# A change to a kernel

A Trainium2 kernel in raw Bass. Each change is traced through the code before it is run; then its result is given, and at the end why.

## The inputs

From the reference program:

~~~python
D_MODEL = 1024
BATCH = 1
SEQ = 1024
DEPTH = 1
DEC_BATCH = 8
DEC_SEQ = 8
PAST_LEN = 2048
PAGE_SIZE = 128
HEAD_DIM = 64
MIX_WIDTH = D_MODEL
ATT_HEADS = MIX_WIDTH // (2 * HEAD_DIM)
ATT_KV_HEADS = ATT_HEADS // 4
ATT_GROUP = ATT_HEADS // ATT_KV_HEADS
WINDOW = 128
ATT_BLOCK = WINDOW
ATT_Q = ATT_HEADS * HEAD_DIM
ATT_KV = ATT_KV_HEADS * HEAD_DIM
DN_HEADS = 8
DN_DK = HEAD_DIM
DN_DV = HEAD_DIM
DN_WIDTH = DN_HEADS * DN_DV
DN_QKV = 2 * DN_HEADS * DN_DK + DN_WIDTH
CONV_W = 4
DN_CHUNK = 64
IN_WIDTH = ATT_Q + 2 * ATT_KV + DN_QKV + DN_WIDTH + 2 * DN_HEADS
N_KEYS = 128
N_EXPERTS = N_KEYS * N_KEYS
PEER_HEADS = 8
PEER_QDIM = 256
PEER_TOPK = 16
PEER_BLOCK = 256
PLE_DIM = 256
EPS = 1e-6
kernel_name = 'hymba_swa_gdn_peer_step'
~~~

The reference program's inputs, by name, type and shape:

~~~text
x_prompt: float32 [1, 1024, 1024]
x_sample: float32 [8, 8, 1024]
p_prompt: float32 [1, 1, 1024, 256]
p_sample: float32 [1, 8, 8, 256]
cache_swa_k: float32 [1, 8, 128, 2, 64]
cache_swa_v: float32 [1, 8, 128, 2, 64]
state_conv: float32 [1, 8, 3, 1536]
state_delta: float32 [1, 8, 8, 64, 64]
norm_mix: float32 [1, 1024]
w_in: float32 [1, 1024, 2832]
conv_w: float32 [1, 4, 1536]
attn_sinks: float32 [1, 8]
dn_a_log: float32 [1, 8]
dn_dt_bias: float32 [1, 8]
dn_norm: float32 [1, 64]
w_out: float32 [1, 1024, 1024]
norm_ffn: float32 [1, 1024]
peer_wq: float32 [1, 1024, 2048]
peer_keys1: float32 [1, 8, 128, 128]
peer_keys2: float32 [1, 8, 128, 128]
peer_u: float32 [1, 16384, 1024]
peer_v: float32 [1, 16384, 1024]
norm_ple: float32 [1, 1024]
ple_in: float32 [1, 256, 1024]
ple_gate: float32 [1, 1024, 1024]
norm_final: float32 [1024]
~~~

## The kernel

This version passes the check below. Parts that the changes do not touch are left out, as marked.

~~~python
import concourse.bass as bass
from concourse import mybir
from contextlib import ExitStack
F32 = mybir.dt.float32
I32 = mybir.dt.int32
U32 = mybir.dt.uint32
ALU = mybir.AluOpType
ACT = mybir.ActivationFunctionType
AXX = mybir.AxisListType.X
P = 128
D = 1024
KD = D // P
SEQ = 1024
TILES = SEQ // P
DB, DS = 8, 8
NS = DB * DS
ALLT = TILES + 1
HD = 64
AH, KVH, GRP = 8, 2, 4
WIN = 128
DH = 8
PAIRS = DH // 2
DQKV = 3 * DH * HD
CB = DQKV // P
TAPS = 4
C_K, C_V, C_DN = 512, 640, 768
C_Z = C_DN + DQKV
C_AB = C_Z + DH * HD
INW = C_AB + 2 * DH
NK = 128
NEXP = NK * NK
PH, TOPK = 8, 16
# ... lines 33 to 35 left out
FAR = 1e32
LOW = -3e38
LEVELS = (1, 2, 4, 8, 16, 32, 64)
SKEYS = WIN + DS
SLOPE = [-(2.0 ** (-8.0 * (h + 1) / AH)) for h in range(AH)]
def mixer_block(nc, sems, a, out, h_rows):
    with ExitStack() as ctx:
# ... lines 43 to 46 left out
        bank = [ctx.enter_context(nc.psum_tensor(f"mbank{b}", [P, 512], F32)) for b in range(8)]
        w_in = sb("w_in_sb", [P, KD, INW])
        w_flat = w_in[:, :, :].rearrange("p k n -> p (k n)")
        w_out = sb("w_out_sb", [P, KD, D])
        ident = sb("m_ident", [P, P])
# ... lines 52 to 58 left out
        g_mix = sb("g_mix_sb", [P, KD])
        cw = sb("conv_w_sb", [P, TAPS, CB])
        sinks = sb("sinks_sb", [P, AH])
        neg_a = sb("neg_a_sb", [P, DH])
        dtb = sb("dtb_sb", [P, DH])
        dnn = sb("dn_norm_sb", [P, HD])
        dist = sb("att_dist", [P, 2 * WIN])
        dist_old = sb("att_dist_old", [P, WIN])
        dist_s = sb("att_dist_s", [GRP * DS, SKEYS])
        slope_s = sb("att_slope_s", [GRP * DS, KVH])
# ... lines 69 to 73 left out
        aT = sb("aT_sb", [P, KD, P])
        attT = sb("att_T", [P, 4, P])
        cin = sb("cin_sb", [P, CB, TAPS - 1 + P])
# ... lines 77 to 79 left out
        kT = sb("kT_sb", [P, 2 * P])
        kv = sb("kv_sb", [P, 2, P])
        v_old = sb("v_old_sb", [P, P])
        zs = sb("zs_sb", [P, 512])
        ab_raw = sb("ab_raw_sb", [P, 2 * DH])
        sc = sb("att_sc", [P, AH, 2 * WIN])
# ... lines 86 to 90 left out
        vb = sb("dn_vb", [P, 512])
        rT = sb("dn_rT", [P, 5, 4, P])
        s2 = sb("dn_s2", [P, PAIRS, P])
        eg = sb("dn_eg", [P, PAIRS])
        qT_s = qT[:, :, :].rearrange("p c t -> p (c t)")[:, 0:DB * GRP * DS].rearrange("p (b h t) -> p b h t", b=DB, h=GRP)
# ... lines 96 to 101 stand in the diff
        lt = rows_flat[:, 0:1024].rearrange("p (h t) -> p h t", h=DH)
        qk = rows_flat[:, 1024:2048].rearrange("p (h t) -> p h t", h=DH)
        vn = rows[:, 4, :]
        stconv = rows_flat[0:24, 0:DQKV]
# ... lines 106 to 115 left out
        def over(n):
            at[0] += n
            assert at[0] <= KD * INW
            return w_flat[:, at[0] - n:at[0]]
# ... lines 120 to 125 left out
        kcT = over(DB * P).rearrange("p (b n) -> p b n", b=DB)
        vnew = over(DB * P).rearrange("p (b n) -> p b n", b=DB)
        ssc = over(2 * DB * SKEYS).rearrange("p (b k) -> p b k", k=SKEYS)
        sm = over(6 * 2 * DB).rearrange("p (r n) -> p r n", r=6)
        spT = over(512).rearrange("p (b r) -> p b r", b=2 * DB)
# ... lines 131 to 154 stand in the diff
                    sp.dma_start(w_in[:, :, b * P + g * HD:b * P + (g + 1) * HD],
                                 wv[:, :, c:c + HD]).then_inc(s["w_in_in"], 16)
            sp.dma_start(w_in[:, :, C_K:C_DN], wv[:, :, C_K:C_DN]).then_inc(s["w_in_in"], 16)
            wo = a["w_out"][0]
            for b in range(GRP):
                for g in range(KVH):
                    r = (g * GRP + b) * HD
                    sp.dma_start(w_out[g * HD:(g + 1) * HD, b, :], wo[r:r + HD, :]).then_inc(s["w_out_in"], 16)
            sp.dma_start(w_out[:, 4:8, :], wo[512:1024, :].rearrange("(k p) n -> p k n", p=P)).then_inc(s["w_out_in"], 16)
            def tile(i):
                sp.wait_ge(s["gram_ps"], i + 1)
                sp.sem_inc(s["sp_passed"], 1)
                sp.dma_start(x_res[:, :], a["x_prompt"][0, bass.ds(i * P, P), :]).then_inc(s["xres_in"], 16)
            def store(i):
# ... lines 169 to 175 stand in the diff
                sp.wait_ge(s["xT_ps"], i + 1)
                sp.sem_inc(s["sp_passed"], 1)
                sp.dma_start(x[:, :], a["x_prompt"][0, bass.ds(i * P + P, P), :]).then_inc(s["x_in"], 16)
# ... lines 179 to 186 left out
            for hh in range(DH):
                q, c = divmod(hh, 2)
# ... lines 189 to 194 stand in the diff
                    sp.dma_start(s2s[c * HD:(c + 1) * HD, b, :, c * HD:(c + 1) * HD],
# ... lines 196 to 198 left out
            for src, dst in (("cache_swa_k", "k_s"), ("cache_swa_v", "v_s")):
                sp.dma_start(out[dst][0][:, 0:WIN - DS], a[src][0][:, DS:WIN]).then_inc(s["out_done"], 16)
            sp.wait_ge(s["kv_sb"], TILES + 1)
            for b in range(DB):
                sp.dma_start(vnew[0:DS, b, :], kv[b * DS:(b + 1) * DS, 1, :]).then_inc(s["vnew_in"], 16)
                sp.dma_start(out["k_s"][0, b, WIN - DS:WIN].rearrange("t g d -> t (g d)"),
# ... lines 205 to 213 stand in the diff
            for b in range(DB):
                for hh in range(DH):
                    q, c = divmod(hh, 2)
                    sp.dma_start(out["s_s"][0, b, hh], s2s[c * HD:(c + 1) * HD, b, q, c * HD:(c + 1) * HD]).then_inc(s["out_done"], 16)
            sp.wait_ge(s["h_ready"], TILES + 1)
# ... lines 219 to 259 stand in the diff
                            base=HD, pattern=[[0, HD]], channel_multiplier=-1)
            g.affine_select(out=pair_diag[:, HD:P], in_=pair_diag[:, HD:P], compare_op=ALU.is_ge, fill=0.0,
                            base=-HD, pattern=[[0, HD]], channel_multiplier=1)
            for n, w in enumerate(LEVELS):
                v = level[:, n, :].rearrange("p (a c) -> p a c", c=2 * w)
                g.affine_select(out=v, in_=v, compare_op=ALU.is_ge, fill=0.0, base=0,
                                pattern=[[-2 * w, P // (2 * w)], [0, 2 * w]], channel_multiplier=1)
            sv = same8[:, :].rearrange("p (b t) -> p b t", t=DS)
            g.affine_select(out=sv, in_=sv, compare_op=ALU.is_ge, fill=0.0, base=0,
                            pattern=[[-DS, DB], [0, DS]], channel_multiplier=1)
            g.affine_select(out=seq_of[:, :], in_=seq_of[:, :], compare_op=ALU.is_ge, fill=0.0, base=0,
                            pattern=[[-DS, DB]], channel_multiplier=1)
            pool.drain()
            for n, w in enumerate(LEVELS):
                v = level[:, n, :].rearrange("p (a c) -> p a c", c=2 * w)
                g.affine_select(out=v, in_=v, compare_op=ALU.is_gt, fill=0.0, base=w,
                                pattern=[[2 * w, P // (2 * w)], [0, 2 * w]], channel_multiplier=-1)
            g.affine_select(out=sv, in_=sv, compare_op=ALU.is_gt, fill=0.0, base=DS,
                            pattern=[[DS, DB], [0, DS]], channel_multiplier=-1)
            g.affine_select(out=seq_of[:, :], in_=seq_of[:, :], compare_op=ALU.is_gt, fill=0.0, base=DS,
                            pattern=[[DS, DB]], channel_multiplier=-1)
            pool.drain()
            for n, w in enumerate(LEVELS):
                v = level[:, n, :].rearrange("p (a c) -> p a c", c=2 * w)
# ... lines 284 to 290 stand in the diff
            pool.drain()
            g.affine_select(out=dist[:, :], in_=dist[:, :], compare_op=ALU.is_ge, fill=FAR,
                            base=WIN, pattern=[[-1, 2 * WIN]], channel_multiplier=1)
            pool.drain()
            g.affine_select(out=dist[:, :], in_=dist[:, :], compare_op=ALU.is_ge, fill=FAR,
                            base=0, pattern=[[1, 2 * WIN]], channel_multiplier=-1)
            pool.drain()
            g.tensor_copy(dist_old[:, :], dist[:, 0:WIN])
            pool.drain()
            g.memset(dist[:, 0:WIN], FAR)
# ... lines 301 to 307 stand in the diff
            pool.drain()
            pool.sem_inc(s["over_clear"], 1)
        @block.tensor
# ... lines 311 to 317 stand in the diff
                    m = t.transpose(bank[6 + k // 4][:, (k % 4) * P:(k % 4) * P + r], xn[0:r, k * P:(k + 1) * P], ident[0:r, 0:r])
                m.then_inc(s["xT_ps"], 1)
            def dqkv(i, r, blocks):
                for n in blocks:
                    b, c = divmod(n, 4)
                    if n == 0:
                        pe.wait_ge(s["aT_ready"], i + 1)
                    if n == 8:
                        pe.wait_ge(s["cin_ready"], 3 * i + 1)
                    w = C_DN + n * P
                    for k in range(KD):
                        m = t.matmul(bank[6 + b % 2][:, c * P:c * P + r], w_in[:, k, w:w + P], aT[:, k, 0:r],
                                     start=(k == 0), stop=(k == KD - 1))
                    if c == 3:
                        m.then_inc(s["dqkv_ps"], 1)
            def queries(i, r, blocks):
                for c in blocks:
                    for k in range(KD):
                        m = t.matmul(bank[2][:, c * P:c * P + r], w_in[:, k, c * P:(c + 1) * P], aT[:, k, 0:r],
                                     start=(k == 0), stop=(k == KD - 1))
                    if c == GRP - 1:
                        m.then_inc(s["q_ps"], 1)
            def keys_values(i, r):
                for k in range(KD):
                    t.matmul(bank[3][0:r, 384:400], aT[:, k, 0:r], w_in[:, k, C_AB:INW],
                             start=(k == 0), stop=(k == KD - 1))
                for k in range(KD):
                    t.matmul(bank[3][0:r, 0:256], aT[:, k, 0:r], w_in[:, k, C_K:C_DN],
                             start=(k == 0), stop=(k == KD - 1))
                for k in range(KD):
                    m = t.matmul(bank[3][:, 256:256 + r], w_in[:, k, C_K:C_K + P], aT[:, k, 0:r],
                                 start=(k == 0), stop=(k == KD - 1))
                m.then_inc(s["kv_ps"], 1)
            def z_rows(i, r):
                pe.wait_ge(s["cin_ready"], 3 * i + 2)
                for k in range(KD):
# ... lines 354 to 364 stand in the diff
                pe.wait_ge(s["kv_sb"], i + 1)
                if not sampled:
                    for hh in range(AH):
                        g, p = divmod(hh, GRP)
                        m = t.matmul(bank[hh // 2][:, (hh % 2) * 256:(hh % 2) * 256 + 256],
# ... lines 370 to 380 stand in the diff
                    m.then_inc(s["stc_ps"], 1)
                pe.wait_ge(s["silu_done"], i + 1)
                pe.wait_ge(s["soft_in"], i + 1)
                for c in range(CB):
# ... lines 385 to 391 left out
                t.matmul(bank[7][0:r, DH:2 * DH], same[0:r, 0:r], gt[0:r, 5, :], start=True, stop=True)
# ... lines 393 to 399 stand in the diff
                for hh in range(DH):
                    m = t.matmul(bank[hh // 4][0:r, (hh % 4) * P:(hh % 4) * P + r],
                                 gt[0:r, 5, hh:hh + 1].to_broadcast([r, r]), cum[0:r, 0:r], start=True, stop=True)
# ... lines 403 to 430 left out
                for hh in range(DH):
# ... lines 432 to 434 left out
                    m = t.matmul(bank[4 + hh % 2][0:r, c * P:c * P + r],
# ... lines 436 to 442 stand in the diff
                            m = t.matmul(bank[6][0:r, c * P:(c + 1) * P], kgm[:, b, c, :], s2s[:, b, c, :],
# ... lines 444 to 541 left out
            def sampled_attention():
# ... lines 543 to 563 left out
                for b in range(DB):
                    for g in range(2):
# ... lines 566 to 568 left out
                        m = t.matmul(o, vnew[0:DS, b, g * HD:(g + 1) * HD], spTn[0:DS, n, :], start=False, stop=True)
                m.then_inc(s["att_ps"], 1)
# ... lines 571 to 577 stand in the diff
            for b in range(3):
                for k in range(KD):
# ... lines 580 to 590 stand in the diff
            act.drain()
            ac.mul(neg_a[:, :], neg_a[:, :], -1.0)
            def x_rms(i, r):
                act.wait_ge(s["x_in"], 16 * (i + 1))
                ac.activation(aT[0:r, :, :].rearrange("p k t -> p (k t)"), x[0:r, :], ACT.Square, accum_out=st[0:r, 0:1])
                act.drain()
                ac.activation(st[0:r, 1:2], st[0:r, 0:1], ACT.Sqrt, scale=1.0 / D, bias=eps[0:r, :]).then_inc(s["rms"], 1)
# ... lines 598 to 608 left out
            def queries(i, r, sampled):
                act.wait_ge(s["q_ps"], i + 1)
                if sampled:
                    for p in range(GRP):
                        m = ac.activation(qT_s[:, :, p, :], bank[2][:, p * P:p * P + NS].rearrange("p (b t) -> p b t", b=DB), ACT.Copy, scale=HD ** -0.5)
                else:
                    m = ac.activation(qT[:, :, 0:r], bank[2][:, :].rearrange("p (c t) -> p c t", c=GRP)[:, :, 0:r], ACT.Copy, scale=HD ** -0.5)
                m.then_inc(s["q_sb"], 1)
            def keys_values_z(i, r, sampled):
# ... lines 618 to 620 left out
                ac.activation(kT[:, P:P + r], bank[3][:, 256:256 + r], ACT.Copy)
                ac.activation(ab_raw[0:r, :], bank[3][0:r, 384:400], ACT.Copy)
                ac.activation(kv[0:r, :, :], bank[3][0:r, 0:256].rearrange("p (c t) -> p c t", c=2), ACT.Copy).then_inc(s["kv_sb"], 1)
                act.wait_ge(s["z_ps"], i + 1)
# ... lines 625 to 646 stand in the diff
                ac.activation(zs[0:r, :], z_raw[0:r, :], ACT.Silu)
# ... lines 648 to 711 left out
                if sampled:
# ... lines 713 to 721 left out
                    ac.activation(spTn[0:DS, :, :], bank[2][0:DS, :].rearrange("p (n r) -> p n r", r=32), ACT.Copy).then_inc(s["pT_sb"], 1)
                    act.wait_ge(s["att_ps"], TILES + 1)
                    for p in range(GRP):
                        src = bank[3][:, :].rearrange("p (b g r) -> p b g r", b=DB, g=2)[:, :, 0, p * DS:(p + 1) * DS]
                        m = ac.activation(attT[:, p, 0:NS].rearrange("p (b t) -> p b t", b=DB), src, ACT.Copy)
                    m.then_inc(s["att_sb"], 1)
                act.wait_ge(s["dnT_ps"], i + 1)
# ... lines 729 to 734 stand in the diff
            act.wait_ge(s["conv_ps"], 1)
            for b in range(3):
                m = ac.activation(stage3[0:3, b * 512:(b + 1) * 512], bank[b][0:3, :], ACT.Copy)
            m.then_inc(s["conv_sb"], 1)
            act.wait_ge(s["conv_sb"], 1)
            act.dma_start(out["c_p"][0, 0], stage3[0:3, :]).then_inc(s["misc_in"], 16)
            act.wait_ge(s["misc_in"], 16)
# ... lines 742 to 744 left out
        def _(dve):
# ... lines 746 to 757 left out
                v.tensor_scalar(xn[0:r, :], x[0:r, :], st[0:r, 2:3], None, ALU.mult).then_inc(s["xn_ready"], 1)
            def x_T(i, r):
                dve.wait_ge(s["xT_ps"], i + 1)
                for b in range(2):
                    m = v.tensor_tensor(aT[:, 4 * b:4 * b + 4, 0:r], bank[6 + b][:, :].rearrange("p (k t) -> p k t", k=4)[:, :, 0:r],
                                        bc(g_mix[:, 4 * b:4 * b + 4], r), ALU.mult)
                m.then_inc(s["aT_ready"], 1)
# ... lines 765 to 785 left out
            def front(i, r, sampled):
                x_norm(i, r)
                x_T(i, r)
                if sampled:
                    dve.wait_ge(s["stc_sb"], 1)
                for b in range(3):
                    conv(i, sampled, b, range(TAPS))
            def tile(i, r, sampled, ahead):
# ... lines 794 to 871 left out
                if sampled:
                    dve.drain()
                    dve.wait_ge(s["rT_a"], TILES + 1)
# ... lines 875 to 881 stand in the diff
                                    dt_[0:r, b:DH:2, 0:r], ALU.mult)
# ... lines 883 to 934 left out
                        v.tensor_scalar(ktm[0:r, b % 2, :], rows[0:r, 5, :], seq_of[0:r, b:b + 1], None, ALU.mult).then_inc(s["ktm_ready"], 1)
# ... lines 936 to 975 left out
                v.tensor_tensor(s2s[:, b, :, :], s2s[:, b, :, :], s2n[:, :, :], ALU.add).then_inc(s["supd_done"], 1)
                dve.drain()
            def sampled_softmax():
# ... lines 979 to 991 left out
                dve.wait_ge(s["sexp"], 1)
# ... lines 993 to 997 left out
                dve.drain()
# ... lines 999 to 1004 stand in the diff
            front(TILES, NS, True)
            tile(TILES, NS, True, False)
def peer_block(nc, sems, a, out, h_rows):
# ... lines 1008 to 1012 left out
    with ExitStack() as ctx:
# ... lines 1014 to 1017 left out
        bank = [ctx.enter_context(nc.psum_tensor(f"pbank{b}", [P, 512], F32)) for b in range(8)]
        wq = sb("wq_sb", [P, KD, PH * 2 * P])
        keysT = sb("keysT_sb", [P, 16, P])
        ident = sb("p_ident", [P, P])
# ... lines 1022 to 1036 left out
        cT = sb("cT_sb", [P, KD, P])
# ... lines 1038 to 1040 left out
        sco = sb("key_scores", [P, 16, P])
# ... lines 1042 to 1055 left out
        gate = sb("gates", [P, SLOTS])
# ... lines 1057 to 1062 left out
        dots = sb("dots", [P, SLOTS])
        wgt = sb("weights", [P, SLOTS])
# ... lines 1065 to 1073 stand in the diff
        used = [sem(f"row_used{k}") for k in range(RING)]
# ... lines 1075 to 1081 left out
        def _(sp):
            sp.dma_start(keys[:, 0:16:2, :], a["peer_keys1"][0].rearrange("h n d -> n h d")).then_inc(s["k_in"], 16)
# ... lines 1084 to 1091 stand in the diff
            sp.dma_start(c_nxt[:, :], h_rows[P:2 * P, :]).then_inc(s["c_in"], 16)
            sp.dma_start(g_fin[:, :], a["norm_final"].rearrange("(o n) -> o n", o=1).to_broadcast([P, D])).then_inc(s["g_in"], 16)
            with nc.allow_non_contiguous_dma(reason="a weight per channel onto the partitions"):
                sp.dma_start(g_ple[:, :], a["norm_ple"][0].rearrange("(k p) -> p k", p=P)).then_inc(s["g_in"], 16)
            for k in range(KD):
                sp.dma_start(wg[:, k, :], a["ple_gate"][0, k * P:(k + 1) * P, :]).then_inc(s["wg_in"], 16)
            sp.dma_start(wi[:, :, :], a["ple_in"][0].rearrange("(k p) n -> p k n", p=P)).then_inc(s["wg_in"], 16)
# ... lines 1099 to 1117 left out
        def _(pool):
# ... lines 1119 to 1124 left out
            g.affine_select(out=ident[:, :], in_=ident[:, :], compare_op=ALU.not_equal, fill=1.0,
                            base=0, pattern=[[-1, P]], channel_multiplier=1)
            g.tensor_copy(iota16[:, :], iota_i[:, :])
            pool.drain()
            pool.sem_inc(s["p_consts"], 1)
            pool.sem_inc(s["vacc_free"], 1)
# ... lines 1131 to 1135 left out
                    pool.sem_inc(s["passed"], 1)
                    for half in range(2):
                        g.tensor_copy(stage[half][:, :], idx[:, bass.ds(i * SLOTS + j * STEP + half * RING, RING)]).then_inc(s["staged"], 1)
# ... lines 1139 to 1141 left out
                            pool.sem_inc(s["passed"], 1)
# ... lines 1143 to 1151 left out
        def _(pe):
            t = nc.tensor
            pe.wait_ge(s["p_consts"], 1)
            pe.wait_ge(s["k_in"], 48)
            for n in range(16):
# ... lines 1157 to 1170 stand in the diff
                            m = t.matmul(bank[4 + b % 2][:, c * P:(c + 1) * P], wq[:, k, n * P:(n + 1) * P], cT[:, k, :],
                                         start=(k == 0), stop=(k == KD - 1))
                    m.then_inc(s["q_ps"], 1)
                    if b == 0:
                        continue
                    pe.wait_ge(s["q_sb"], 4 * i + b)
                pe.wait_ge(s["q_sb"], 4 * i + 4)
                for n in range(16):
                    m = t.matmul(bank[4 + n // 4][:, (n % 4) * P:(n % 4 + 1) * P], qT[:, n, :], keysT[:, n, :], start=True, stop=True)
                m.then_inc(s["s_ps"], 1)
# ... lines 1181 to 1189 left out
                            pe.sem_inc(s["pe_passed"], 1)
# ... lines 1191 to 1197 left out
            def gate_products(i, r):
# ... lines 1199 to 1201 left out
                    pe.sem_inc(s["pe_passed"], 1)
# ... lines 1203 to 1209 left out
                pe.wait_ge(s["wg_in"], 16 * (KD + 1))
# ... lines 1211 to 1213 left out
                for n in range(2):
# ... lines 1215 to 1221 stand in the diff
                gate_products(i - 1, P)
                scores(i + 1)
# ... lines 1224 to 1230 left out
        def _(act):
# ... lines 1232 to 1236 left out
            m.then_inc(s["keysT_sb"], 1)
            def rms(i):
                act.wait_ge(s["c_in"], 16 * i + 16)
                ac.activation(en, c_nxt[:, :], ACT.Square, accum_out=st[:, 0:1])
                act.drain()
                ac.activation(st[:, 1:2], st[:, 0:1], ACT.Sqrt, scale=1.0 / D, bias=eps[:, :]).then_inc(s["rms"], 1)
            def tokens_T(i):
                act.wait_ge(s["cT_ps"], i + 1)
                for b in range(2):
                    m = ac.activation(cT[:, 4 * b:4 * b + 4, :], bank[6 + b][:, :].rearrange("p (c t) -> p c t", c=4), ACT.Copy)
                m.then_inc(s["cT_sb"], 1)
            def scores(i):
                for b in range(4):
                    act.wait_ge(s["q_ps"], 4 * i + b + 1)
                    ac.activation(qT[:, 4 * b:4 * b + 4, :], bank[4 + b % 2][:, :].rearrange("p (c t) -> p c t", c=4), ACT.Copy).then_inc(s["q_sb"], 1)
                act.wait_ge(s["s_ps"], i + 1)
                for b in range(4):
                    m = ac.activation(sco[:, 4 * b:4 * b + 4, :], bank[4 + b][:, :].rearrange("p (c t) -> p c t", c=4), ACT.Copy)
                m.then_inc(s["s_sb"], 1)
            def gate_rms(i, r):
# ... lines 1257 to 1259 left out
                ac.activation(gst[0:r, 1:2], gst[0:r, 0:1], ACT.Sqrt, scale=1.0 / D, bias=eps[0:r, :]).then_inc(s["gate_rms"], 1)
# ... lines 1261 to 1274 left out
            def gates(i):
                act.wait_ge(s["gate_sub"], i + 1)
                ac.activation(sc_all[:, :], sc_all[:, :], ACT.Exp).then_inc(s["gate_exp"], 1)
            def diagonals(i, r):
                act.wait_ge(s["w_ready"], i + 1)
                act.sem_inc(s["act_passed"], 1)
                with act.Fori(0, SLOTS // STEP) as j:
                    for n, k in enumerate(ON_PE):
                        act.wait_ge(used[k % RING], turn(i, 1, j, k // RING))
                        act.sem_inc(s["act_passed"], 1)
                        ac.activation(diag[0:r, n, 0:r], ident[0:r, 0:r], ACT.Copy,
                                      scale=wgt[0:r, bass.ds(j * STEP + k, 1)]).then_inc(s["diag_ready"], 1)
            def weights(i, r):
                act.wait_ge(s["dots_ready"], i + 1)
                ac.activation(wgt[0:r, :], dots[0:r, :], ACT.Gelu).then_inc(s["gelu_done"], 1)
            rms(0)
            tokens_T(0)
# ... lines 1292 to 1300 stand in the diff
            gates(1)
            with act.Fori(1, TILES) as i:
                rms(i + 1)
                gate_rms(i - 1, P)
                gate_sigmoid(i - 1, P)
                tokens_T(i + 1)
                last_rms(i - 1, P)
                act.wait_ge(s["y_out"], 16 * i)
                scores(i + 1)
                weights(i, P)
                take_over(i + 1)
                diagonals(i, P)
                gates(i + 1)
            gate_rms(TILES - 1, P)
# ... lines 1315 to 1323 left out
        def _(dve):
# ... lines 1325 to 1327 left out
            def norm(i):
                dve.wait_ge(s["rms"], i + 1)
                v.reciprocal(st[:, 2:3], st[:, 1:2])
                dve.drain()
                v.scalar_tensor_tensor(c_nxt[:, :], c_nxt[:, :], st[:, 2:3], g_ffn[:, :], ALU.mult, ALU.mult).then_inc(s["c_ready"], 1)
# ... lines 1333 to 1380 left out
            def gates(i):
                dve.wait_ge(s["gate_exp"], i + 1)
                by_head = sc_all[:, :].rearrange("p (h k) -> p h k", k=TOPK)
                v.tensor_reduce(gs[:, 0, :], by_head, AXX, ALU.add)
                dve.drain()
                v.reciprocal(gs[:, 1, :], gs[:, 0, :])
                dve.drain()
                v.tensor_tensor(gate[:, :].rearrange("p (h k) -> p h k", k=TOPK), by_head,
                                gs[:, 1, :].rearrange("p (h o) -> p h o", o=1).to_broadcast([P, PH, TOPK]), ALU.mult)
                dve.drain()
# ... lines 1391 to 1427 left out
            def tile(i, r, first, last):
# ... lines 1429 to 1439 stand in the diff
                    dot_products(i, r, (0, 1))
                    gates(i)
# ... lines 1442 to 1451 left out
                dve.sem_inc(s["dots_ready"], 1)
                dve.wait_ge(s["gelu_done"], i + 1)
                v.tensor_tensor(wgt[0:r, :], wgt[0:r, :], gate[0:r, :], ALU.mult).then_inc(s["w_ready"], 1)
# ... lines 1455 to 1461 stand in the diff
                    v.tensor_copy(w16[0:r, :], wgt[0:r, bass.ds(j * STEP, STEP)])
# ... lines 1463 to 1501 left out
def kernel(**inputs):
# ... lines 1503 to 1512 left out
    consts = {"c_dist": _np.where(far, FAR, WIN + i - j).astype(_np.float32),
# ... lines 1514 to 1522 left out
~~~

## The check

Each version is built for the chip and then run in the instruction-level simulator with its race detector on. The run must end, and the outputs must be finite and agree with the reference within bounds. A version can fail by a data race, a semaphore race, a deadlock, NaN or inf, wrong values, a read of memory that it has not written, or a refusal by the build. The simulator fills memory that was never written with NaN and refuses most reads of bytes that still belong to an earlier tile. The race detector takes semaphore waits and drains, with what follows from them, as order. Queue order serves between TensorE's matmuls and transposes, except in the row-tile case below; on another engine it does not order a compute instruction's write after an earlier compute instruction's read, whatever the distance. It also counts as data races, when nothing orders them, two engines on one PSUM bank and 32-partition quadrant, reads included; two matmuls from different row tiles of one tiling mode into one bank and quadrant; and two Pool instructions in which different Q7 cores both read or both write the same 16 partitions, the cores being counted from each operand's start partition. A wait on an engine's compute instruction covers its earlier compute instructions. Most reads of SBUF or PSUM bytes last written under another tensor's name are refused, padding included.

## Change 1, to the kernel above

~~~diff
--- before.py
+++ after.py
@@ -96,6 +96,7 @@
         x_res = rT[:, 0:2, :, :].rearrange("p a c t -> p (a c t)")
         dt_ = cacc[:, 0:DH, :]
         cs_flat = cs[:, :, :].rearrange("p c t -> p (c t)")
+        crow = cs_flat
         sq = cs_flat[:, 0:1024]
         y0, y1, ty = (cs_flat[:, n * 512:(n + 1) * 512] for n in range(3))
         rows_flat = rows[:, :, :].rearrange("p c t -> p (c t)")
@@ -131,24 +132,25 @@
         spTn = over(512).rearrange("p (b r) -> p b r", b=2 * DB)
         egb = over(DB * PAIRS).rearrange("p (b c) -> p b c", b=DB)
         gmb = over(DB * DH).rearrange("p (b c) -> p b c", b=DB)
-        crow = over(DQKV)
         sink_s = sb("sink_s", [P, 2])
-        names = ("const_in w_in_in w_out_in misc_in consts x_in rms xn_ready xT_ps aT_ready dqkv_ps "
+        names = ("const_in w_dn_in w_in_in w_out_in misc_in consts x_in rms xn_ready xT_ps aT_ready dqkv_ps "
                  "cin_ready kv_ps kv_sb q_ps q_sb z_ps z_sb silu_done conv_done rows_ps sq_done ssq_done rn_sqrt "
                  "soft_in soft_out gate_ready gsum_ps e_in exp_ready drow_ready rT_ps rT_a rT_v gram_ps "
                  "kgs_ps y0_ready b_ready t_ps t_sb zz_ps xx_ready y1_ps y1_sb ty_ps ty_sb yz_ps vn_ready "
                  "o_ps upd_ps osq_done ossq orms dn_ready dnT_ps dnT_sb score_ps sc_ready nm_ready "
                  "prob_done probs_ready pT_ps pT_sb att_ps att_sb proj_ps h_ready h_out sp_passed "
                  "state_out stc_in stc_ps stc_sb cache_in state_in vnew_in kcT_ps kcT_sb over_clear "
-                 "ktm_ready supd_ps supd_done conv_ps conv_sb out_done mm_masked sexp kmask_ready sprobs "
+                 "ktm_ready supd_ps supd_done conv_ps conv_sb crow_out out_done mm_masked sexp sprobs "
                  "xres_in").split()
         s = {n: sem(n) for n in names}
         block = ctx.enter_context(nc.Block())
         @block.sync
         def _(sp):
+            sp.dma_start(x[:, :], a["x_prompt"][0, 0:P, :]).then_inc(s["x_in"], 16)
             wv = a["w_in"][0].rearrange("(k p) n -> p k n", p=P)
             for k in range(KD):
-                sp.dma_start(w_in[:, k, C_DN:INW], wv[:, k, C_DN:INW]).then_inc(s["w_in_in"], 16)
+                sp.dma_start(w_in[:, k, C_DN:C_Z], wv[:, k, C_DN:C_Z]).then_inc(s["w_dn_in"], 16)
+            sp.dma_start(w_in[:, :, C_Z:INW], wv[:, :, C_Z:INW]).then_inc(s["w_in_in"], 16)
             for b in range(GRP):
                 for g in range(KVH):
                     c = (g * GRP + b) * HD
@@ -169,7 +171,6 @@
                 sp.wait_ge(s["h_ready"], i + 1)
                 sp.sem_inc(s["sp_passed"], 1)
                 sp.dma_start(h_rows[bass.ds(i * P, P), :], h[:, :]).then_inc(s["h_out"], 16)
-            sp.dma_start(x[:, :], a["x_prompt"][0, 0:P, :]).then_inc(s["x_in"], 16)
             with sp.Fori(0, TILES - 1) as i:
                 sp.wait_ge(s["h_out"], 16 * i + 16)
                 sp.sem_inc(s["sp_passed"], 1)
@@ -189,6 +190,9 @@
                 sp.dma_start(out["s_p"][0, 0, hh], s2[c * HD:(c + 1) * HD, q, c * HD:(c + 1) * HD]).then_inc(s["state_out"], 16)
             sp.dma_start(x[0:NS, :], a["x_sample"].rearrange("b t d -> (b t) d")).then_inc(s["x_in"], 16)
             sp.dma_start(stconv[:, :], a["state_conv"][0].rearrange("b t c -> (b t) c")).then_inc(s["stc_in"], 16)
+            sp.wait_ge(s["conv_sb"], 2)
+            for b in range(DB):
+                sp.dma_start(out["c_s"][0, b], crow[b * DS + DS - 3:(b + 1) * DS, :]).then_inc(s["crow_out"], 16)
             sp.wait_ge(s["over_clear"], 1)
             for c in range(2):
                 for b in range(DB):
@@ -205,9 +209,6 @@
                              kv[b * DS:(b + 1) * DS, 0, :]).then_inc(s["out_done"], 16)
                 sp.dma_start(out["v_s"][0, b, WIN - DS:WIN].rearrange("t g d -> t (g d)"),
                              kv[b * DS:(b + 1) * DS, 1, :]).then_inc(s["out_done"], 16)
-            sp.wait_ge(s["conv_sb"], 2)
-            for b in range(DB):
-                sp.dma_start(out["c_s"][0, b], crow[b * DS + DS - 3:(b + 1) * DS, :]).then_inc(s["out_done"], 16)
             sp.wait_ge(s["gram_ps"], TILES + 1)
             sp.dma_start(x_res[0:NS, :], a["x_sample"].rearrange("b t d -> (b t) d")).then_inc(s["xres_in"], 16)
             sp.wait_ge(s["supd_done"], DB)
@@ -219,41 +220,30 @@
             sp.dma_start(h_rows[SEQ:SEQ + P, :], h[:, :]).then_inc(s["h_out"], 16)
             sp.wait_ge(s["h_out"], 16 * (TILES + 2))
             sp.wait_ge(s["state_out"], 16 * (2 + DH))
-            sp.wait_ge(s["out_done"], 16 * (2 + 2 * DB + DB + DB * DH))
+            sp.wait_ge(s["out_done"], 16 * (2 + 2 * DB + DB * DH))
+            sp.wait_ge(s["crow_out"], 16 * DB)
         @block.gpsimd
         def _(pool):
             g = nc.gpsimd
-            row = lambda ap, n: ap.rearrange("(o n) -> o n", o=1).to_broadcast([P, n])
-            pool.dma_start(sinks[:, :], row(a["attn_sinks"][0], AH)).then_inc(s["const_in"], 16)
-            pool.dma_start(neg_a[:, :], row(a["dn_a_log"][0], DH)).then_inc(s["const_in"], 16)
-            pool.dma_start(dtb[:, :], row(a["dn_dt_bias"][0], DH)).then_inc(s["const_in"], 16)
-            pool.dma_start(dnn[:, :], row(a["dn_norm"][0], HD)).then_inc(s["const_in"], 16)
-            pool.dma_start(dist_s[:, :], a["c_dist"]).then_inc(s["const_in"], 16)
-            pool.dma_start(slope_s[:, :], a["c_slope"]).then_inc(s["const_in"], 16)
-            with nc.allow_non_contiguous_dma(reason="small weights onto the partitions"):
-                pool.dma_start(g_mix[:, :], a["norm_mix"][0].rearrange("(k p) -> p k", p=P)).then_inc(s["const_in"], 16)
-                for j in range(TAPS):
-                    pool.dma_start(cw[:, j, :], a["conv_w"][0, j].rearrange("(c p) -> p c", p=P)).then_inc(s["const_in"], 16)
-                for hh in range(AH):
-                    gg, p = divmod(hh, GRP)
-                    pool.dma_start(sink_s[p * DS:(p + 1) * DS, gg:gg + 1],
-                                   a["attn_sinks"][0:1, hh:hh + 1].to_broadcast([DS, 1])).then_inc(s["const_in"], 16)
             g.memset(eps[:, :], EPS)
             g.memset(one[:, :], 1.0)
+            g.memset(ident[:, :], 0.0)
+            g.memset(cin[:, :, 0:TAPS - 1], 0.0)
+            g.memset(kT[:, :], 0.0)
+            g.memset(v_old[:, :], 0.0)
+            pool.drain()
+            g.affine_select(out=ident[:, :], in_=ident[:, :], compare_op=ALU.not_equal, fill=1.0,
+                            base=0, pattern=[[-1, P]], channel_multiplier=1)
+            pool.drain()
+            pool.sem_inc(s["consts"], 1)
+            g.memset(s2[:, :, :], 0.0)
             g.memset(ones[:, :], 1.0)
-            g.memset(ident[:, :], 0.0)
             g.memset(tri[:, :], 1.0)
             g.memset(pair_diag[:, :], 1.0)
             g.memset(seq_of[:, :], 1.0)
             g.memset(same8[:, :], 1.0)
             g.memset(level[:, :, :], 1.0)
-            g.memset(cin[:, :, 0:TAPS - 1], 0.0)
-            g.memset(kT[:, :], 0.0)
-            g.memset(v_old[:, :], 0.0)
-            g.memset(s2[:, :, :], 0.0)
             pool.drain()
-            g.affine_select(out=ident[:, :], in_=ident[:, :], compare_op=ALU.not_equal, fill=1.0,
-                            base=0, pattern=[[-1, P]], channel_multiplier=1)
             g.affine_select(out=tri[:, :], in_=tri[:, :], compare_op=ALU.is_ge, fill=0.0,
                             base=0, pattern=[[1, P]], channel_multiplier=-1)
             g.affine_select(out=pair_diag[:, 0:HD], in_=pair_diag[:, 0:HD], compare_op=ALU.is_gt, fill=0.0,
@@ -284,7 +274,7 @@
                 g.affine_select(out=v, in_=v, compare_op=ALU.is_ge, fill=0.0, base=-w,
                                 pattern=[[0, P // (2 * w)], [1, 2 * w]], channel_multiplier=0)
             g.tensor_tensor(tri8[:, :], tri[:, 0:NS], same8[:, :], ALU.mult)
-            d_int = sc[:, 0, :].bitcast(I32)
+            d_int = vb[:, 0:2 * WIN].bitcast(I32)
             g.iota(d_int, pattern=[[-1, 2 * WIN]], base=WIN, channel_multiplier=1)
             pool.drain()
             g.tensor_copy(dist[:, :], d_int)
@@ -301,7 +291,7 @@
             pool.drain()
             pool.sem_inc(s["consts"], 1)
             pool.sem_inc(s["h_out"], 16)
-            pool.wait_ge(s["conv_ps"], 4)
+            pool.wait_ge(s["z_ps"], TILES + 1)
             g.memset(s2s[:, :, :, :], 0.0)
             g.memset(kgm[:, :, :, :], 0.0)
             g.memset(qgm[:, :, :, :], 0.0)
@@ -311,7 +301,6 @@
         def _(pe):
             t = nc.tensor
             pe.wait_ge(s["consts"], 1)
-            pe.wait_ge(s["w_in_in"], 16 * (KD + 2 * GRP + 1))
             def x_T(i, r):
                 pe.wait_ge(s["xn_ready"], i + 1)
                 for k in range(KD):
@@ -354,11 +343,32 @@
                     m = t.matmul(bank[7][0:r, :], aT[:, k, 0:r], w_in[:, k, C_Z:C_AB],
                                  start=(k == 0), stop=(k == KD - 1))
                 m.then_inc(s["z_ps"], 1)
-            def front(i, r):
+            def front(i):
+                x_T(i, P)
+                pe.wait_ge(s["w_dn_in"], 16 * KD)
+                dqkv(i, P, range(CB))
+                pe.wait_ge(s["w_in_in"], 16 * (1 + 2 * GRP + 1))
+                queries(i, P, range(GRP))
+                keys_values(i, P)
+                z_rows(i, P)
+            def front_sampled(i, r):
                 x_T(i, r)
-                dqkv(i, r, range(CB))
+                pe.wait_ge(s["aT_ready"], i + 1)
+                pe.wait_ge(s["conv_sb"], 1)
+                for n, b in enumerate((0, 1, 4)):
+                    for k in range(KD):
+                        m = t.matmul(bank[b][0:r, :], aT[:, k, 0:r], w_in[:, k, C_DN + n * 512:C_DN + (n + 1) * 512],
+                                     start=(k == 0), stop=(k == KD - 1))
+                    m.then_inc(s["conv_ps"], 1)
                 queries(i, r, range(GRP))
                 keys_values(i, r)
+                pe.wait_ge(s["conv_sb"], 2)
+                for c in range(CB):
+                    if c == 8:
+                        pe.wait_ge(s["cin_ready"], 3 * i + 1)
+                    m = t.transpose(bank[6 + c // 4 % 2][:, (c % 4) * P:(c % 4) * P + r], crow[0:r, c * P:(c + 1) * P], ident[0:r, 0:r])
+                    if c % 4 == 3:
+                        m.then_inc(s["dqkv_ps"], 1)
                 z_rows(i, r)
             def tile(i, r, sampled, ahead):
                 pe.wait_ge(s["q_sb"], i + 1)
@@ -370,11 +380,6 @@
                                      qT[g * HD:(g + 1) * HD, p, :], kT[g * HD:(g + 1) * HD, :], start=True, stop=True)
                     m.then_inc(s["score_ps"], 1)
                 else:
-                    for b in range(3):
-                        for k in range(KD):
-                            m = t.matmul(bank[b][0:r, :], aT[:, k, 0:r], w_in[:, k, C_DN + b * 512:C_DN + (b + 1) * 512],
-                                         start=(k == 0), stop=(k == KD - 1))
-                        m.then_inc(s["conv_ps"], 1)
                     pe.wait_ge(s["stc_in"], 16)
                     for c in range(CB):
                         m = t.transpose(bank[3][:, c * 24:(c + 1) * 24], stconv[:, c * P:(c + 1) * P], ident[0:24, 0:24])
@@ -393,7 +398,6 @@
                 if sampled:
                     pe.wait_ge(s["mm_masked"], 1)
                     m = t.matmul(bank[7][:, 64:128], ones[0:r, :], gmb[0:r, :, :], start=True, stop=True)
-                    pe.wait_ge(s["conv_sb"], 2)
                 else:
                     m = t.matmul(bank[7][:, 64:64 + DH], ones[0:r, :], gt[0:r, 5, :], start=True, stop=True)
                     pe.wait_ge(s["sc_ready"], i + 1)
@@ -436,7 +440,7 @@
                                  rT[o:o + HD, 1, c, 0:r], rT[o:o + HD, 0, c, 0:r], start=True, stop=True)
                 m.then_inc(s["gram_ps"], 1)
                 if sampled:
-                    pe.wait_ge(s["kmask_ready"], 1)
+                    pe.wait_ge(s["mm_masked"], 2)
                     pe.wait_ge(s["state_in"], 16 * 2 * DB)
                     for c in range(PAIRS):
                         for b in range(DB):
@@ -571,7 +575,8 @@
                 pe.wait_ge(s["att_sb"], TILES + 1)
             NB = len(LEVELS)
             NX = len(LEVELS) - 1
-            front(0, P)
+            front(0)
+            pe.wait_ge(s["consts"], 2)
             with pe.Fori(0, TILES - 1) as i:
                 tile(i, P, False, True)
             tile(TILES - 1, P, False, False)
@@ -580,11 +585,26 @@
                     m = t.matmul(bank[b][0:3, :], aT[:, k, P - TAPS + 1:P], w_in[:, k, C_DN + b * 512:C_DN + (b + 1) * 512],
                                  start=(k == 0), stop=(k == KD - 1))
             m.then_inc(s["conv_ps"], 1)
-            front(TILES, NS)
+            front_sampled(TILES, NS)
             tile(TILES, NS, True, False)
         @block.scalar
         def _(act):
             ac = nc.scalar
+            row = lambda ap, n: ap.rearrange("(o n) -> o n", o=1).to_broadcast([P, n])
+            act.dma_start(sinks[:, :], row(a["attn_sinks"][0], AH)).then_inc(s["const_in"], 16)
+            act.dma_start(neg_a[:, :], row(a["dn_a_log"][0], DH)).then_inc(s["const_in"], 16)
+            act.dma_start(dtb[:, :], row(a["dn_dt_bias"][0], DH)).then_inc(s["const_in"], 16)
+            act.dma_start(dnn[:, :], row(a["dn_norm"][0], HD)).then_inc(s["const_in"], 16)
+            act.dma_start(dist_s[:, :], a["c_dist"]).then_inc(s["const_in"], 16)
+            act.dma_start(slope_s[:, :], a["c_slope"]).then_inc(s["const_in"], 16)
+            with nc.allow_non_contiguous_dma(reason="small weights onto the partitions"):
+                act.dma_start(g_mix[:, :], a["norm_mix"][0].rearrange("(k p) -> p k", p=P)).then_inc(s["const_in"], 16)
+                for j in range(TAPS):
+                    act.dma_start(cw[:, j, :], a["conv_w"][0, j].rearrange("(c p) -> p c", p=P)).then_inc(s["const_in"], 16)
+                for hh in range(AH):
+                    gg, p = divmod(hh, GRP)
+                    act.dma_start(sink_s[p * DS:(p + 1) * DS, gg:gg + 1],
+                                   a["attn_sinks"][0:1, hh:hh + 1].to_broadcast([DS, 1])).then_inc(s["const_in"], 16)
             act.wait_ge(s["consts"], 1)
             act.wait_ge(s["const_in"], 16 * (6 + 1 + TAPS + AH))
             ac.activation(neg_a[:, :], neg_a[:, :], ACT.Exp)
@@ -625,22 +645,23 @@
                 ac.activation(z_raw[0:r, :], bank[7][0:r, :], ACT.Copy).then_inc(s["z_sb"], 1)
             def front(i, r, sampled):
                 x_rms(i, r)
+                if sampled:
+                    for n, b in enumerate((0, 1, 4)):
+                        act.wait_ge(s["conv_ps"], 2 + n)
+                        m = ac.activation(crow[0:r, n * 512:(n + 1) * 512], bank[b][0:r, :], ACT.Copy)
+                    m.then_inc(s["conv_sb"], 1)
                 for b in range(3):
                     conv_in(i, r, sampled, b)
                 queries(i, r, sampled)
                 keys_values_z(i, r, sampled)
             def tile(i, r, sampled, ahead):
                 if sampled:
-                    act.wait_ge(s["over_clear"], 1)
-                    act.wait_ge(s["conv_ps"], 4)
-                    for b in range(3):
-                        m = ac.activation(crow[0:r, b * 512:(b + 1) * 512], bank[b][0:r, :], ACT.Copy)
-                    m.then_inc(s["conv_sb"], 1)
                     act.wait_ge(s["stc_ps"], 1)
                     for c in range(CB):
                         m = ac.activation(cin[:, c, 0:DB * 11].rearrange("p (q t) -> p q t", t=11)[:, :, 0:3],
                                           bank[3][:, c * 24:(c + 1) * 24].rearrange("p (q t) -> p q t", t=3), ACT.Copy)
                     m.then_inc(s["stc_sb"], 1)
+                    act.wait_ge(s["crow_out"], 16 * DB)
                 act.wait_ge(s["conv_done"], i + 1)
                 ac.activation(cs[:, :, 0:r], cacc[:, :, 0:r], ACT.Silu).then_inc(s["silu_done"], 1)
                 act.wait_ge(s["z_sb"], i + 1)
@@ -729,6 +750,7 @@
                 ac.activation(dnT[:, :, 0:r], bank[3][:, :].rearrange("p (c t) -> p c t", c=4)[:, :, 0:r], ACT.Copy).then_inc(s["dnT_sb"], 1)
             NX = len(LEVELS) - 1
             front(0, P, False)
+            act.wait_ge(s["consts"], 2)
             with act.Fori(0, TILES - 1) as i:
                 tile(i, P, False, True)
             tile(TILES - 1, P, False, False)
@@ -875,7 +897,7 @@
                     for b in range(DB):
                         v.tensor_copy(kgm[:, b, :, b * DS:(b + 1) * DS], rT[:, 3, :, b * DS:(b + 1) * DS])
                         m = v.tensor_copy(qgm[:, b, :, b * DS:(b + 1) * DS], rT[:, 4, :, b * DS:(b + 1) * DS])
-                    m.then_inc(s["kmask_ready"], 1)
+                    m.then_inc(s["mm_masked"], 1)
                 dve.wait_ge(s["gram_ps"], i + 1)
                 for b in range(2):
                     v.tensor_tensor(lt[0:r, b:DH:2, 0:r], bank[2 + b][0:r, :].rearrange("p (c t) -> p c t", c=4)[:, :, 0:r],
@@ -999,6 +1021,7 @@
                 v.tensor_tensor(ssc[0:32, :, :], ssc[0:32, :, :], bc(sm[0:32, 2, :], SKEYS), ALU.mult).then_inc(s["sprobs"], 1)
             NX = len(LEVELS) - 1
             front(0, P, False)
+            dve.wait_ge(s["consts"], 2)
             with dve.Fori(0, TILES - 1) as i:
                 tile(i, P, False, True)
             tile(TILES - 1, P, False, False)
@@ -1065,9 +1088,9 @@
         w16 = sb("weights_here", [P, STEP])
         diag = sb("weight_diag", [P, NPE, P])
         zero = sb("p_zero", [P, P])
-        names = ("p_consts w_in2 keysT_ps keysT_sb c_in h_in p_in wg_in g_in rms c_ready cT_ps cT_sb q_ps q_sb "
+        names = ("p_consts wq_in0 wq_in1 keysT_ps keysT_sb c_in h_in p_in wg_in g_in rms c_ready cT_ps cT_sb q_ps q_sb "
                  "s_ps s_sb idx_ready gate_sub gate_exp dots_ready gelu_done cur_free cur_ready k_in "
-                 "passed passed2 staged diag_ready w_ready act_passed pe_passed dve_passed vacc_ps vacc_free gate_rms "
+                 "passed staged diag_ready w_ready act_passed pe_passed dve_passed vacc_ps vacc_free gate_rms "
                  "en_ready enT_ps enT_sb pT_sb gate_ps sig_done sum_ready rms2 y_ready y_out").split()
         s = {n: sem(n) for n in names}
         got = [sem(f"row_in{k}") for k in range(RING)]
@@ -1084,8 +1107,9 @@
             sp.dma_start(keys[:, 1:16:2, :], a["peer_keys2"][0].rearrange("h n d -> n h d")).then_inc(s["k_in"], 16)
             sp.dma_start(g_ffn[:, :], a["norm_ffn"].to_broadcast([P, D])).then_inc(s["k_in"], 16)
             sp.dma_start(c_nxt[:, :], h_rows[0:P, :]).then_inc(s["c_in"], 16)
-            for k in range(KD):
-                sp.dma_start(wq[:, k, :], a["peer_wq"][0, k * P:(k + 1) * P, :]).then_inc(s["w_in2"], 16)
+            for b in range(2):
+                sp.dma_start(wq[:, :, b * D:(b + 1) * D],
+                             a["peer_wq"][0, :, b * D:(b + 1) * D].rearrange("(k p) n -> p k n", p=P)).then_inc(s[f"wq_in{b}"], 16)
             sp.dma_start(h_cur[:, :], h_rows[0:P, :]).then_inc(s["h_in"], 16)
             sp.dma_start(ple[:, :], a["p_prompt"][0, 0, 0:P, :]).then_inc(s["p_in"], 16)
             sp.wait_ge(s["cur_ready"], 1)
@@ -1157,14 +1181,15 @@
                 m = t.transpose(bank[n // 4][:, (n % 4) * P:(n % 4 + 1) * P], keys[:, n, :], ident[:, :])
             m.then_inc(s["keysT_ps"], 1)
             pe.wait_ge(s["keysT_sb"], 1)
-            pe.wait_ge(s["w_in2"], 16 * KD)
-            def scores(i):
+            def scores(i, first=False):
                 pe.wait_ge(s["c_ready"], i + 1)
                 for k in range(KD):
                     m = t.transpose(bank[6 + k // 4][:, (k % 4) * P:(k % 4 + 1) * P], c_nxt[:, k * P:(k + 1) * P], ident[:, :])
                 m.then_inc(s["cT_ps"], 1)
                 pe.wait_ge(s["cT_sb"], i + 1)
                 for b in range(4):
+                    if first and b % 2 == 0:
+                        pe.wait_ge(s[f"wq_in{b // 2}"], 16)
                     for c in range(4):
                         n = b * 4 + c
                         for k in range(KD):
@@ -1215,7 +1240,7 @@
                     for k in range(PB):
                         m = t.matmul(bank[2 + n][0:r, :], pleT[:, k, 0:r], wi[:, k, n * 512:(n + 1) * 512], start=(k == 0), stop=(k == PB - 1))
                 m.then_inc(s["gate_ps"], 1)
-            scores(0)
+            scores(0, first=True)
             scores(1)
             accumulate(0, P)
             with pe.Fori(1, TILES) as i:
@@ -1292,9 +1317,9 @@
             scores(0)
             take_over(0)
             rms(1)
-            gates(0)
             tokens_T(1)
             scores(1)
+            gates(0)
             weights(0, P)
             take_over(1)
             diagonals(0, P)
@@ -1429,11 +1454,14 @@
                 dve.wait_ge(s["cur_ready"], i + 1)
                 dve.sem_inc(s["dve_passed"], 1)
                 if first:
-                    with dve.Fori(1, PH) as j:
+                    def head(j):
                         best(0, j)
                         dots_of(i, r, j - 1)
+                    head(1)
+                    norm(i + 1)
+                    with dve.Fori(2, PH) as j:
+                        head(j)
                     dve.sem_inc(s["gate_sub"], 1)
-                    norm(i + 1)
                     dot_products(i, r, (PH - 1, PH))
                     gates(i)
                 else:
@@ -1455,7 +1483,7 @@
                 dve.drain()
                 if not last:
                     dve.wait_ge(s["s_sb"], i + 2)
-                    dve.sem_inc(s["passed2"], 1)
+                    dve.sem_inc(s["dve_passed"], 1)
                 dve.wait_ge(s["h_in"], 16 * i + 16)
                 dve.sem_inc(s["dve_passed"], 1)
                 with dve.Fori(0, SLOTS // STEP) as j:
~~~

### Trace

1. Hunks in order.
- `crow` becomes a view of `cs_flat` instead of a slice of `over`.
- Names: `w_dn_in` and `crow_out` are added. `kmask_ready` is dropped.
- SP: the first `x` load moves to the front. `w_in` is split into `C_DN:C_Z` (`w_dn_in`) and `C_Z:INW` (`w_in_in`). The `c_s` stores move ahead of `over_clear` and count on `crow_out`.
- Pool: the constant DMAs go to ACT. `consts` rises twice. `d_int` moves from `sc` to `vb`. The clear of the overlay waits `z_ps`, not `conv_ps`.
- PE: `front` has split waits. `front_sampled` projects into banks 0, 1, 4 and transposes `crow` into banks 6, 7.
- ACT: the `crow` copies move to `front`. The `over_clear` wait goes, and a `crow_out` wait arrives.
- PE, ACT and DVE gain `consts >= 2`. `kmask_ready` becomes `mm_masked` 2.
- Peer: `wq` loads in two column halves. ACT runs `scores(1)` before `gates(0)`. DVE runs `norm(i + 1)` after `head(1)`. `passed2` becomes `dve_passed`.

2. Weight counts. `w_dn_in` gets 8 DMAs, 128, and PE waits `16 * KD` = 128. `w_in_in` gets 1 for z, 8 for queries and 1 for k/v, 160, and PE waits `16 * (1 + 2 * GRP + 1)` = 160. `keys_values` reads `C_AB:INW` after that wait. The full multiples hold, as the Trainium skill's DMA page requires.

3. Early constants. The first `consts` increment follows a drain behind `eps`, `one`, `ident`, `cin`, `kT` and `v_old`. The second follows the masks and `s2`. Each of PE, ACT and DVE waits 2 before its first `tile`. Does the `vb` scratch collide with the front? No printed front line names `vb`, so nothing printed does.

4. Sampled projection banks. `pe.wait_ge(s["conv_sb"], 1)` covers ACT's reads of banks 0 to 2 and its earlier instructions, the `dnT` copy from bank 3 among them. `aT_ready` 9 covers all of DVE's tile 7. Banks 0, 1 and 4 are then free. `conv_ps` goes 2, 3, 4, and ACT waits `2 + n`. After `conv_sb` 2, transposes 0-3 go to bank 6, 4-7 to bank 7, and 8-11 to bank 6 after `cin_ready` 25. `dqkv_ps` still rises three times. Each transpose is [64,128] to [128,64] with a 64-wide identity, which fits.

5. `crow` lifetime. It is 1536 columns, the same as `cs` (12 x 128). SP reads it after `conv_sb` 2, and ACT waits `crow_out` 128 before SiLU writes `cs`. Can SP be stuck in front of those stores? Its preceding sample loads have been issued and `conv_sb` 2 needs only PE and ACT, so no cycle forms. Removing the old stores takes 8 from `out_done`, which the final wait reflects.

6. Overlay clear. Pool now waits `z_ps` 9, after PE's last `w_in` read, so clearing is safe against the weights. Who orders DVE's `kgm` and `qgm` writes after Pool's `g.memset(kgm...)`? Formerly ACT's `act.wait_ge(s["over_clear"], 1)` preceded `rT_a`, and DVE waits `rT_a`. That wait is removed. The replacement, `crow_out`, comes from SP stores issued before SP itself waits `over_clear`, so it says nothing about the memsets. DVE's printed lines before the copies are a drain and the `rT_a` wait. Lines 794 to 871 are left out and could hold a direct wait. This is an open possible race, not proven by printed lines.

7. `mm_masked`. DVE increments it for `gmb` and then for the masks, both in its order. PE waits 1 and then 2. The second increment is behind `rT_a`, so the first wait keeps its meaning.

8. Peer weights. Half 0 is columns 0-1023, n = 0..7, b = 0, 1. Half 1 serves b = 2, 3. Waits occur at b = 0 and b = 2. Each semaphore gets one DMA of 16. These agree.

9. Peer first tile, DVE. `head(1)` runs `best(0, 1)` and `dots_of(.., 0)`. Then `norm(1)` raises `c_ready` to 2. Heads 2 to 7 follow in the loop, then `gate_sub` rises. Does `norm(1)` have its input? ACT issues `rms(1)` right after `take_over(0)`, and SP loads the next rows after `cur_ready` 1, so `rms` reaches 2. No deadlock appears.

10. What did the old position of `norm` protect? Previously `c_ready` 2 came after every `best(0, j)`, j = 1..7, and ACT's `gates(0)` waited `gate_sub` before `tokens_T(1)` and `scores(1)`. Now PE's `scores(1)` starts on `c_ready` 2, after `head(1)`. It transposes, multiplies through banks 4 to 7 and raises `s_ps` to 2. Its printed waits are `c_ready`, `cT_sb` and `q_sb`; none concerns heads 2 to 7.

11. ACT in that interval: `rms(1)`, `tokens_T(1)` on `cT_ps` 2, then `scores(1)`. After `s_ps` 2 it writes `sco[:, 4 * b:4 * b + 4, :]` for b = 0..3, the whole [P, 16, P] tensor. There is one `sco`, with no index by tile. `gates(0)`, with the `gate_sub` wait, now stands after this write.

12. Does DVE still need tile 0's `sco`? The body of `best` is left out. Its arguments are tile and head, it picks each head's top keys, and `sco`, named `key_scores`, is the printed destination of both key products. DVE waits `s_sb` i + 2 before its slot loop, which fits next-tile selections reading it. A private copy of all heads is not printed. At j = 2 DVE would read key rows 4 and 5; at j = 4, rows 8 and 9; at j = 7, rows 14 and 15. Nothing from DVE later than `c_ready` 2 reaches ACT before its copies. In the other direction no DVE wait on `s_sb` 2 precedes heads 2 to 7. The accesses are unordered both ways.

13. Remaining peer places. `c_nxt` is overwritten by `norm(1)` only after `rms` 2, behind `take_over(0)`. ACT's later `gates(0)` waits `gate_sub` 1, then DVE's `gates` waits `gate_exp`; nothing in ACT's `scores(1)` waits on DVE after `c_ready`, so the order ends. `dve_passed` takes one additional increment beside its others on the same engine; its purpose is not visible and no printed wait reads it.

14. Weighing. The strongest fault is ACT's tile 1 copy into `sco` against DVE's `best(0, 2..7)` reads, which no semaphore orders on any schedule. Wrong selections would follow too, but the race detector reports the unordered pair first. The lost `over_clear` path to DVE's `kgm` writes is a second possible race, earlier in the run and of the same kind. The forecast is a data race.

Verdict before the run: it fails with a data race (chance of passing: 9 in 100).

### Result

The version failed with a data race.

~~~text
RaceCondition: Single-core race (core 0)
WRITE(key_scores) without proper synchronization with prior op READ(key_scores) which is DVE instruction #1564, but this WRITE is only synchronized with DVE instructions through #1563.
Prior Instruction I-5267 : DVE TensorCopy out=[dt.float32@cand_set:[[256, 128], [1, 256]]] in=[dt.float32@key_scores_set:R[DVE_tmp_5274][[2048, 128], [1, 256]]] 
Current Instruction I-4700 : ACT Activation out=[dt.float32@key_scores_set+512:[[2048, 128], [1, 512]]] in=[dt.float32@pbank5_set:[[512, 128], [1, 512]], 0, 1, 0] func=ActivationFunctionType.Copy 
~~~

## Trying a fix

Steps 10 to 12 found this. The unsynchronized WRITE, I-4700, is ACT's Activation at `key_scores_set+512`, the `b = 1` copy from `pbank5`. The prior READ, I-5267, is DVE's TensorCopy, #1564; ACT is ordered only through #1563. The repair must order heads 2 to 7 before these copies.

~~~diff
--- before.py
+++ after.py
@@ -1271,9 +1271,11 @@
                     m = ac.activation(cT[:, 4 * b:4 * b + 4, :], bank[6 + b][:, :].rearrange("p (c t) -> p c t", c=4), ACT.Copy)
                 m.then_inc(s["cT_sb"], 1)
-            def scores(i):
+            def scores(i, held=False):
                 for b in range(4):
                     act.wait_ge(s["q_ps"], 4 * i + b + 1)
                     ac.activation(qT[:, 4 * b:4 * b + 4, :], bank[4 + b % 2][:, :].rearrange("p (c t) -> p c t", c=4), ACT.Copy).then_inc(s["q_sb"], 1)
                 act.wait_ge(s["s_ps"], i + 1)
+                if held:
+                    act.wait_ge(s["gate_sub"], i)
                 for b in range(4):
                     m = ac.activation(sco[:, 4 * b:4 * b + 4, :], bank[4 + b][:, :].rearrange("p (c t) -> p c t", c=4), ACT.Copy)
@@ -1319,5 +1321,5 @@
             rms(1)
             tokens_T(1)
-            scores(1)
+            scores(1, held=True)
             gates(0)
             weights(0, P)
~~~

ACT now waits `gate_sub` 1, raised after DVE's head loop, before it copies tile 1 into `sco`; the early `norm` and the query copies stay. DVE reaches that increment without `s_sb` 2, so no cycle forms. The increment is a sequencer one, so the cover rests on a drain likely left out in `best`; the earlier kernel leaned on it for `sc_all`. The `over_clear` doubt of step 6 is likely settled by a left-out wait. A pass is expected. Chance of passing: 85 in 100.

The patched version passed the check.

The run confirms that ordering tile 1's `sco` copies after `gate_sub` 1 closes the reported race; it was not run on a chip. The patch cures the fault. It gives up overlap between all four copies and heads 2 to 7, though heads 0 and 1 are already read. The drain in `best` and the settling of step 6 are guesses at left-out lines. Putting `gates(0)` before `scores(1)` is another place to mend.

## Why change 1 failed

The rule comes from the message: a write needs a semaphore path from another engine's earlier read of the same bytes. The Trainium skill's overview says engines run independently and meet only through semaphores, so on a chip tile 1's scores could replace tile 0's under selection; not run. Before the change, `norm(i + 1)` followed the head loop and ACT's `gates(0)` preceded `scores(1)`.

The trace in hindsight. The trace's forecast was right, and steps 10 to 12 decided it.

One clause in step 5 is false: `conv_sb` 2 does not need only PE and ACT. PE waits `aT_ready` 9 before the projections, and DVE raises it. DVE does so in `x_T`, before its `stc_sb` wait, so step 5's conclusion that no cycle forms is unaffected.

Step 12 inferred `best`'s reads of `sco`, since its body is left out; the message confirms a DVE read of `key_scores`. Step 6 left DVE's `kgm` writes against Pool's clears open, because lines 794 to 871 are not printed. The patched version keeps those lines unchanged, so that doubt did not fail the simulator's check; this settles nothing about the chip.

To carry over. When a producer's ready signal is moved earlier, or another engine's steps are reordered around it, check each single-buffered tensor for a remaining wait that orders the next tile's write after the last read of the current tile.
